# A change to a kernel

A Trainium2 kernel in raw Bass. Each change is traced through the code before it is run; then its result is given, and at the end why.

## The inputs

From the reference program:

~~~python
D_MODEL = 1024
BATCH = 1
SEQ = 1024
DEPTH = 1
CTX_LEN = 256
GRID_W = 64
D_MIX = D_MODEL
GLA_WIDTH = D_MIX // 2
CONV_WIDTH = D_MIX // 4
POOL_WIDTH = D_MIX - GLA_WIDTH - CONV_WIDTH
GLA_HEADS = 4
GLA_DV = GLA_WIDTH // GLA_HEADS
GLA_DK = GLA_DV // 2
GLA_KEY_WIDTH = GLA_HEADS * GLA_DK
GATE_RANK = 16
GATE_TAU = 16.0
CHUNK = 64
CONV_K = 3
CONV_HEADS = 4
POOL_WINDOWS = (2, 4, 8, 16)
POOL_GROUP = POOL_WIDTH // len(POOL_WINDOWS)
D_FF = 4 * D_MODEL
N_MOD = 6
EPS = 1e-6
Q_OFF = 0
K_OFF = Q_OFF + GLA_KEY_WIDTH
V_OFF = K_OFF + GLA_KEY_WIDTH
G_OFF = V_OFF + GLA_WIDTH
R_OFF = G_OFF + 2 * GATE_RANK
CB_OFF = R_OFF + GLA_WIDTH
CC_OFF = CB_OFF + CONV_WIDTH
CH_OFF = CC_OFF + CONV_WIDTH
P_OFF = CH_OFF + CONV_WIDTH
IN_COLS = P_OFF + POOL_WIDTH
kernel_name = 'hybrid_gla_conv_pool_dit_trunk'
_drawn_inputs = setup_inputs
def setup_inputs(seed: int = 0) -> dict:
    key = jax.random.key(seed)
    ks = jax.random.split(key, 20)
    f32 = jnp.float32
    nrm = lambda k, shape, s: jax.random.normal(k, shape, f32) * s
    return {
        'x': nrm(ks[0], (BATCH, SEQ, D_MODEL), 1.0),
        'c': nrm(ks[1], (BATCH, D_MODEL), 1.0),
        'ctx': nrm(ks[2], (BATCH, CTX_LEN, D_MODEL), 1.0),
        'c_ctx': nrm(ks[3], (D_MODEL,), 1.0),
        'w_mod': nrm(ks[4], (DEPTH, D_MODEL, N_MOD * D_MODEL), 0.5 * D_MODEL ** -0.5),
        'b_mod': nrm(ks[5], (DEPTH, N_MOD * D_MODEL), 0.02),
        'norm1_w': 1.0 + nrm(ks[6], (DEPTH, D_MODEL), 0.02),
        'norm2_w': 1.0 + nrm(ks[7], (DEPTH, D_MODEL), 0.02),
        'w_in': nrm(ks[8], (DEPTH, D_MODEL, IN_COLS), D_MODEL ** -0.5),
        'gla_gate_w': nrm(ks[9], (DEPTH, 2, GATE_RANK, GLA_KEY_WIDTH), GATE_RANK ** -0.5),
        'gla_gate_b': jax.random.uniform(ks[10], (DEPTH, 2, GLA_KEY_WIDTH), f32, 1.0, 5.0),
        'gla_norm_w': 1.0 + nrm(ks[11], (DEPTH, GLA_DV), 0.02),
        'conv_w': nrm(ks[12], (DEPTH, CONV_K, CONV_WIDTH), CONV_K ** -0.5),
        'pool_w': nrm(ks[13], (DEPTH, len(POOL_WINDOWS), POOL_GROUP, POOL_GROUP), POOL_GROUP ** -0.5),
        'pool_scale': 1.0 + nrm(ks[14], (DEPTH, POOL_WIDTH), 0.02),
        'w_out': nrm(ks[15], (DEPTH, D_MIX, D_MODEL), D_MIX ** -0.5),
        'w_mlp1': nrm(ks[16], (DEPTH, D_MODEL, D_FF), D_MODEL ** -0.5),
        'w_mlp2': nrm(ks[17], (DEPTH, D_FF, D_MODEL), D_FF ** -0.5),
        'final_norm_w': 1.0 + nrm(ks[18], (D_MODEL,), 0.02),
    }
def setup_inputs(seed=0):
    import zlib
    import numpy as np
    out = dict(_drawn_inputs(seed))
    spreads = {}
    factors = {'norm1_w': 6.302,
     'norm2_w': 41.263,
     'gla_gate_w': 2.749,
     'gla_norm_w': 64.0,
     'pool_scale': 64.0,
     'final_norm_w': 8.427,
     'ctx': 5.58,
     'c_ctx': 8.0,
     'gla_gate_b': 3.481}
    for name, (base, spread) in spreads.items():
        noise = np.random.default_rng([zlib.crc32(name.encode()), seed]).standard_normal(out[name].shape)
        drawn = base * np.exp(spread * noise) if base else spread * noise
        out[name] = __import__('jax').numpy.asarray(drawn.astype(out[name].dtype))
    for name, factor in factors.items():
        out[name] = (out[name] * factor).astype(out[name].dtype)
    return out
~~~

## The kernel

This version passes the check below. Parts that the changes do not touch are left out, as marked.

~~~python
from contextlib import ExitStack
import concourse.bass as bass
from concourse import mybir
F32 = mybir.dt.float32
F32R = mybir.dt.float32r
U8 = mybir.dt.uint8
U32 = mybir.dt.uint32
ALU = mybir.AluOpType
ACT = mybir.ActivationFunctionType
P = 128
D = 1024
KT = D // P
N = 1024
NC = 256
NA = N + NC
HALF = 512
HEADS, DK, DV = 4, 64, 128
CH = 64
# ... lines 19 to 23 left out
WINDOWS = (2, 4, 8, 16)
RANK = 16
# ... lines 26 to 28 left out
CK = D
KIB = 1024
# ... lines 31 to 45 left out
ACC_A, ACC_C, ACC_B = range(3)
PARTS = ((ACC_A, 0, 0, True), (ACC_C, 1, 1, True), (ACC_A, 0, 1, False), (ACC_C, 0, 1, False),
# ... lines 48 to 103 left out
for _g, _q in enumerate((36, 68)):
    put(_q // 8, _q % 8, "md", _g)
for _jobs in PLAN.values():
    _jobs.sort(key=lambda job: (job[0] != "O"))
# ... lines 108 to 124 stand in the diff
S_OF = {job: s for s, job in enumerate(SMALL)}
COLS = {}
_at = 0
for _name, _w in (("cc", 2 * KT), ("bmod", 6 * KT), ("n1", KT), ("n2", KT), ("fw", KT), ("gb", 4),
                  ("gnw", 1), ("cw", 6), ("ps", 2), ("eps", 1), ("one", 1),
                  ("ident", P), ("ones", P), ("inv", 2 * SEG), ("maskf", P), ("maskb", P), ("pw", 2 * P)):
    COLS[_name] = (_at, _at + _w)
    _at += _w
NSMALL = _at
NFIRST = COLS["inv"][0]
def hybrid_trunk(nc, wstream, wg_in, wm1, wm2, xt, ct, small_in, gw_in, out):
    ctx = ExitStack()
    with ctx:
        cursor = [(nc.sbuf_base + 63) // 64 * 64]
        def at(name, shape, dt, offset):
            return nc.alloc_sbuf_tensor_at(name, shape, dt, offset=offset)
# ... lines 141 to 146 left out
        raw = at("raw", [P, 2, KT, P], F32, raw_at)
        w_hi = at("w_hi", [P, 2, KT, P], F32R, w_hi_at)
        w_lo = at("w_lo", [P, 2, KT, P], F32R, w_lo_at)
# ... lines 150 to 156 stand in the diff
        shift_dif = at("shift_dif", [P, KP], F32, GAIN2)
        SMALL_AT = area(NSMALL * 4)
        small = at("small", [P, NSMALL], F32, SMALL_AT)
        def col(name, rows=P):
            a, b = COLS[name]
            return small[0:rows, a:b]
        def one_col(name, i, rows=slice(0, P)):
            return small[rows, COLS[name][0] + i:COLS[name][0] + i + 1]
        ident, ones = col("ident"), col("ones")
        silu_c = at("silu_c", [P, 2 * KT], F32, area(64))
        AB1 = area(KT * 16)
        ab1 = at("ab1", [P, KT, 4], F32, AB1)
# ... lines 169 to 185 left out
        ZB = area(16 * KIB)
# ... lines 187 to 190 left out
        ZT = area(16 * KIB)
        ZF = cursor[0]
        assert nc.sbuf_usable_end - ZF >= 18 * KIB, nc.sbuf_usable_end - ZF
        assert len({place % LINE for place in (raw_at, w_hi_at, w_lo_at, HA, STATE, EARLY, ZB)}) == 1
        xs = at("xs", [P, KT, NA], F32, ZB)
# ... lines 196 to 202 stand in the diff
        c_hi = at("c_hi", [P, KT, NC], F32R, ZT)
        c_lo = at("c_lo", [P, KT, NC], F32R, ZT + 8 * KIB)
# ... lines 205 to 274 left out
        main = ctx.enter_context(nc.psum_tensor("main", [P, 2, N], F32))
        ob = ctx.enter_context(nc.psum_tensor("ob", [P, N], F32))
        sm = ctx.enter_context(nc.psum_tensor("sm", [P, 2, HALF], F32))
        def sem(name):
            return ctx.enter_context(nc.semaphore(name))
        small_in_done = sem("small_loaded")
        masks_loaded = sem("masks_loaded")
        gw_loaded = sem("gw_loaded")
        gw_rounded = sem("gw_rounded")
# ... lines 284 to 291 stand in the diff
        x2_loaded = [sem("x2_loaded0"), sem("x2_loaded1")]
        out_stored = sem("out_stored")
# ... lines 294 to 296 left out
        hi_made = sem("hi_made")
        split_done = sem("split_done")
        tile_done = sem("tile_done")
        main_free = [sem("main_free0"), sem("main_free1")]
        ctx_free = [sem("ctx_free0"), sem("ctx_free1")]
        small_done = sem("small_done")
        small_free = [sem("small_free0"), sem("small_free1")]
        c_exp = sem("c_exp")
# ... lines 305 to 316 stand in the diff
        gate_log = sem("gate_log")
        gate_dif = sem("gate_dif")
# ... lines 319 to 409 left out
        def small_freed(s):
            return small_free[s % 2], s // 2 + 1
# ... lines 412 to 442 left out
        def h_set(j):
            if j in SUM_AT:
                return h_sum[j][:, 0, :, :], h_sum[j][:, 1, :, :]
            half, ks = {0: (0, slice(0, KP)), 5: (0, slice(KP, KT)), 3: (1, slice(KP, KT))}[j]
            return h_hi[half][:, ks, :], h_lo[half][:, ks, :]
        def hid_bank(acc, odd):
# ... lines 449 to 457 stand in the diff
        def product_bank(s, acc, q):
            return bank(((2, 0, 4), (6, 4, 0))[s][acc] + q)
# ... lines 460 to 464 left out
        block = ctx.enter_context(nc.Block())
        @block.sync
# ... lines 467 to 473 stand in the diff
                sp.dma_start(raw[:, t % 2, :, :].rearrange("p k c -> p (k c)"), wstream[t]).then_inc(raw_loaded[t % 2], 16)
            def load_mod(n):
                if n >= 2:
                    sp.wait_ge(mod_taken, n - 1)
# ... lines 478 to 495 stand in the diff
            loads += [(KT * (t - 3) + 3, 1, load_tile, t) for t in range(4, T_OUT + 2)]
            for _, _, load, n in sorted(loads, key=lambda x: (x[0], x[1], x[3])):
                load(n)
            sp.wait_ge(o_done, 2 * HEADS)
            sp.dma_start(X[:, 0:4, :], xt[0:4].rearrange("k p n -> p k n")).then_inc(x2_loaded[0], 16)
# ... lines 501 to 610 left out
            for n, half in enumerate((1, 0)):
                cols = slice(half * HALF, (half + 1) * HALF)
# ... lines 613 to 620 left out
        def _(pool):
            link = chain(pool, pool_chain)
            pool.memset(silu_wide[:, :, :], 0.0).then_inc(wide_cleared, 1)
            pool.wait_ge(small_in_done, 16)
# ... lines 625 to 627 left out
            hi, lo = wg_parts[:, :, 0:2 * RANK], wg_parts[:, :, 2 * RANK:4 * RANK]
            link(pool.tensor_scalar(hi, wg[:, :, :], 1.0, None, ALU.mult))
            pool.tensor_tensor(lo, wg[:, :, :], hi.bitcast(F32), ALU.subtract).then_inc(wg_split, 1)
            def split(b, n, linked):
                pool.tensor_tensor(w_hi[:, b, :, :], raw[:, b, :, :], ones.unsqueeze(1).broadcast_to([P, KT, P]),
                                   ALU.mult).then_inc(linked, 1)
# ... lines 634 to 639 stand in the diff
                for i in (2, 3):
                    pool.wait_ge(*small_freed(S_OF[("u", h, i)]))
                for q in range(NCH - 1):
# ... lines 643 to 648 left out
                    pool.tensor_tensor(tst[DK:P, h % 2, c - 1, :], tst[DK:P, h % 2, c - 1, :], scaled_state[DK:P, :],
                                       ALU.add).then_inc(states_backward, 1)
# ... lines 651 to 739 left out
            for n, half in enumerate((1, 0)):
                cols = slice(half * HALF, (half + 1) * HALF)
# ... lines 742 to 745 left out
        def _(pe):
# ... lines 747 to 775 left out
            def squares_summed(acc_made, nth, s_out, half):
                pe.wait_ge(acc_made, KT + half)
                cols = slice(half * HALF, (half + 1) * HALF)
                pe.matmul(sm[:, half, :], ones, acc2[:, cols], start=True, stop=False)
                pe.wait_ge(sq_last, 2 * nth + half + 1)
                pe.matmul(sm[:, half, :], ones, sq2[:, cols], start=False, stop=True).then_inc(s_out, 1)
            def context_product(m, w_h, w_l, rows):
                for k in range(KT):
                    for w, x, begin, end in ((w_h, c_hi, k == 0, False), (w_h, c_lo, False, False),
                                             (w_l, c_hi, False, k == KT - 1)):
                        ins = pe.matmul(ob[0:rows, (m % 2) * HALF:(m % 2) * HALF + NC], w(k), x[:, k, :],
                                        start=begin, stop=end)
                return ins
            def modulation_rows(j):
# ... lines 790 to 799 stand in the diff
                s = S_OF[("turn", j)]
# ... lines 801 to 813 stand in the diff
            def sums_of(squares, halves, with_context, first, last):
                for half in halves:
                    ins = pe.matmul(main[:, 1, half * HALF:(half + 1) * HALF], ones, squares[:, half * HALF:(half + 1) * HALF],
                                    start=first, stop=last)
# ... lines 818 to 836 stand in the diff
                return s % 2
            def v_to_tokens(h, i):
# ... lines 839 to 844 left out
                ins.then_inc(small_done, 1)
# ... lines 846 to 869 left out
            def updates(h, n):
# ... lines 871 to 876 left out
                for q in range(4):
                    for r, b in enumerate(banks):
                        rows, c = slice(r * CH, (r + 1) * CH), chunks_of(n + r)[q]
# ... lines 880 to 883 left out
            def scores(h, i, d):
# ... lines 885 to 888 left out
                for q in range(4):
                    t = slice((4 * i + q) * P, (4 * i + q + 1) * P)
                    for e, b in enumerate(banks):
                        rows = slice(e * DK, (e + 1) * DK)
# ... lines 893 to 923 left out
            def mod_product(g):
# ... lines 925 to 928 left out
                ins.then_inc(small_done, 1)
            jobs = {"vt": v_to_tokens, "kt": k_to_tokens, "kc": kc_to_tokens, "cs": context_state, "u": updates,
                    "A": scores, "O": outputs, "ns": head_sums, "pl": pool_product, "md": mod_product}
            def gate_products(j):
# ... lines 933 to 940 left out
                pe.matmul(ob[:, (m % 2) * HALF:(m % 2) * HALF + NC], gw_parts[:, j, :], zsb[:, N:NA], start=True, stop=True)
                for half in range(2):
# ... lines 943 to 994 stand in the diff
                m = M_OF[name]
                pe.wait_ge(split_done, t + 1)
                if m <= M_OF["K1"]:
                    pe.wait_ge(*ctx_freed(m - 2))
                    context_product(m, lambda k: w_hi[:, t % 2, k, :], lambda k: w_lo[:, t % 2, k, :], P)
# ... lines 1000 to 1079 left out
            def hidden_products(i, odd, nth=3):
                for n, j in enumerate(HID_ORDER):
                    acc = PARTS[j][0]
# ... lines 1083 to 1100 left out
                    parts = h_set(j)
# ... lines 1102 to 1152 left out
            def last_sums(n, half):
                cols = slice(half * HALF, (half + 1) * HALF)
# ... lines 1155 to 1168 left out
        def _(act):
# ... lines 1170 to 1180 left out
            act.wait_ge(small_in_done, 16)
            act.activation(csig[:, :], col("cc"), ACT.Exp, scale=-1.0).then_inc(c_exp, 1)
            act.wait_ge(ctx_loaded, 16)
            def copy_rows(j):
                s = S_OF[("rows", j)]
# ... lines 1186 to 1198 stand in the diff
            log1(slice(HALF, N), main[:, 1, HALF:N])
            log1(slice(N, NA), ob[:, HALF:HALF + NC])
            act.wait_ge(rs1_made, 2)
            act.activation(rs1[:, HALF:NA], rs1[:, HALF:NA], ACT.Exp, scale=-0.5).then_inc(rs1_made, 1)
            act.wait_ge(sums1_done, 2)
            log1(slice(0, HALF), main[:, 1, 0:HALF])
            act.wait_ge(rs1_made, 4)
            act.activation(rs1[:, 0:HALF], rs1[:, 0:HALF], ACT.Exp, scale=-0.5).then_inc(rs1_made, 1)
            def weight_high(t):
                act.wait_ge(raw_loaded[t % 2], 16 * (t // 2 + 1))
                if t >= 2:
                    act.wait_ge(tile_done, stream_free(t - 2))
# ... lines 1211 to 1237 stand in the diff
                    act.activation(gw_parts[96:128, :, :], gw[96:128, :, :], ACT.Copy)
                    act.activation(gw_hi[64:96, :, :], gw[64:96, :, :], ACT.Copy).then_inc(gw_rounded, 1)
            def v_to_tokens(h, i):
                s = S_OF[("vt", h, i)]
                act.wait_ge(small_done, s + 1)
                if i < 2:
                    act.activation(vtok[:, 4 * i:4 * i + 4, h * DV:(h + 1) * DV],
                                   sm[:, s % 2, :].rearrange("p (t e) -> p t e", t=4), ACT.Copy).then_inc(small_free[s % 2], 1)
                else:
                    act.activation(vct0[:, h * DV:(h + 1) * DV], sm[:, s % 2, 0:DV], ACT.Copy)
                    act.activation(vct1[:, h * DV:(h + 1) * DV], sm[:, s % 2, DV:2 * DV], ACT.Copy).then_inc(small_free[s % 2], 1)
# ... lines 1249 to 1284 left out
            def outputs(h, i):
                if i == 1:
# ... lines 1287 to 1290 left out
                    act.activation(sqo[:, :], ob[:, :], ACT.Square).then_inc(sqo_made, 1)
            def head_sums(h, i):
                s = S_OF[("ns", h, i)]
                act.wait_ge(small_done, s + 1)
                half = slice(i * HALF, (i + 1) * HALF)
                rsqrt(rso[:, half], sm[:, s % 2, :], DV, rso_made, small_freed(s))
            def pool_product(i, half):
                s = S_OF[("pl", i, half)]
                act.wait_ge(small_done, s + 1)
                act.activation(ypool[:, i, half * HALF:(half + 1) * HALF], sm[:, s % 2, :], ACT.Copy,
                               scale=one_col("ps", i)).then_inc(small_free[s % 2], 1)
            jobs = {"vt": v_to_tokens, "kt": k_to_tokens, "kc": kc_to_tokens, "cs": context_state, "u": updates,
                    "mx": decay_states, "O": outputs,
# ... lines 1304 to 1310 stand in the diff
                act.activation(zsb[64:96, :], zsb[0:32, :].bitcast(F32), ACT.Copy).then_inc(z_copied, 1)
            def after_v(h, m):
                if h >= 1:
                    act.wait_ge(small_done, S_OF[("vt", h - 1, 2)] + 1)
                act.activation(vtmp[:, N:NA], ob[:, (m % 2) * HALF:(m % 2) * HALF + NC], ACT.Copy).then_inc(ctx_free[m % 2], 1)
                act.activation(vtmp[:, 0:N], main[:, m % 2, :], ACT.Copy).then_inc(main_free[m % 2], 1)
            def gates(j):
                m = M_OF[f"g{j}"]
                act.wait_ge(gate_min, j + 1)
                act.activation(t2[:, 0:N], main[:, m % 2, :], ACT.Abs, bias=one_col("gb", j)).then_inc(main_free[m % 2], 1)
                act.activation(t2[:, N:NA], ob[:, (m % 2) * HALF:(m % 2) * HALF + NC], ACT.Abs,
                               bias=one_col("gb", j)).then_inc(ctx_free[m % 2], 1)
# ... lines 1323 to 1389 left out
            def residual_squares(m0, acc_made, sq_made, nth, sums_done, rs_made, before, between, after):
                def square(i, b):
# ... lines 1392 to 1395 left out
                    if nth == 0:
                        act.activation(xg[:, :, bass.ds(i * 2 + b, 1), :],
                                       X[:, bass.ds(i * 2 + b, 1), :].rearrange("p k (h c) -> p h k c", h=2), ACT.Copy,
                                       scale=gain2[:, bass.ds(i * 2 + b, 1)]).then_inc(xg_made, 1)
# ... lines 1400 to 1402 left out
                def square_half(k, half, s_out):
                    cols = slice(half * HALF, (half + 1) * HALF)
                    act.activation(sq2[:, cols], X[:, k, cols], ACT.Square).then_inc(s_out, 1)
                def scale_half(k, half):
                    if nth == 0:
                        cols = slice(half * HALF, (half + 1) * HALF)
# ... lines 1409 to 1640 left out
            def scale_out(n, half):
                cols = slice(half * HALF, (half + 1) * HALF)
# ... lines 1643 to 1645 left out
            def last_rsqrt(n, half):
                act.wait_ge(sums3_done, n + 1)
                dst = rs2[:, half * HALF:(half + 1) * HALF]
                act.activation(dst, bank(2 + n), ACT.Ln, bias=col("eps"), scale=1.0 / D).then_inc(rs3_log, 1)
                act.wait_ge(rs3_log, n + 1)
                act.activation(bank(4 + n), dst, ACT.Exp, scale=-0.5).then_inc(rs3_made, 1)
                act.activation(dst, dst, ACT.Exp, scale=-0.5).then_inc(rs3_copied, 1)
# ... lines 1653 to 1659 left out
            scale_out(1, 0)
        @block.vector
# ... lines 1662 to 1667 stand in the diff
            tt(silu_c[:, :], csig[:, :], col("cc"), ALU.mult)
            dve.wait_ge(wide_cleared, 1)
            tt(silu_wide[:, :, 0:2], csig[:, :].rearrange("p (k v) -> p k v", v=2),
               col("cc").rearrange("p (k v) -> p k v", v=2), ALU.mult)
# ... lines 1672 to 1748 stand in the diff
            weight_low(1)
            dve.wait_ge(tile_done, 1)
            dve.tensor_copy(zsb[96:128, 0:N], main[32:64, 0, :])
            dve.tensor_copy(zsb[96:128, N:NA], ob[32:64, 0:NC])
            dve.wait_ge(z_copied, 1)
            tt(zsb[32:64, 0:N], main[0:32, 0, :], zsb[0:32, 0:N].bitcast(F32), ALU.subtract).then_inc(main_free[0], 1)
            tt(zsb[32:64, N:NA], ob[0:32, 0:NC], zsb[0:32, N:NA].bitcast(F32), ALU.subtract).then_inc(ctx_free[0], 1)
            def chain_states(h, part):
                if part == 0:
                    for i in (2, 3):
                        dve.wait_ge(*small_freed(S_OF[("u", h, i)]))
# ... lines 1760 to 1842 left out
            def after_p(i, m):
# ... lines 1844 to 1852 left out
                for r in range(2):
                    rows, w = slice(64 * r, 64 * r + 64), WINDOWS[2 * i + r]
# ... lines 1855 to 2062 left out
            def add_out(i, odd, n, acc, at, row, half):
                dve.wait_ge(hid_prod, i * NPART + (at + 1 - 2 * NPART))
                dve.wait_ge(y_copied, i * 3 + (-3 if n == 1 else -5 if n == 0 else -4))
                y = hid_block(odd, row, half)
                tt(y, y, hid_bank(acc, odd), ALU.add).then_inc(y_added, 1)
# ... lines 2068 to 2104 left out
            t_low(0, 0, 6)
            sum_low(3)
            w1_low(2, 5, 0)
# ... lines 2108 to 2118 stand in the diff
            t_low(1, 1, 4)
            t_low(1, 1, 6)
            third_out(2, 0)
# ... lines 2122 to 2162 left out
            def read(c, s, j, pairs=(0, 1)):
                acc, row, half, _ = PARTS[j]
                cols = slice(half * HALF, (half + 1) * HALF)
# ... lines 2166 to 2228 left out
            def scale_out(n, half, blocks):
                cols = slice(half * HALF, (half + 1) * HALF)
# ... lines 2231 to 2258 left out
    at = {}
# ... lines 2260 to 2263 left out
        at[name] = start
# ... lines 2265 to 2267 left out
        cols = slice(c * CK, (c + 1) * CK)
# ... lines 2269 to 2271 left out
    wm1 = w_mod[:, :2 * D].reshape(KT, P, 2, KT // 2, 2, P).transpose(3, 1, 0, 4, 2, 5).reshape(KT // 2, P, 4 * KT * P)
# ... lines 2273 to 2284 left out
    parts = {
        "cc": np.stack([by_feature(a["c"][0]), by_feature(a["c_ctx"])], axis=2),
        "bmod": by_feature(a["b_mod"][0]), "n1": by_feature(a["norm1_w"][0]), "n2": by_feature(a["norm2_w"][0]),
        "fw": by_feature(a["final_norm_w"]), "gb": a["gla_gate_b"][0].reshape(2, HEADS, DK).transpose(0, 2, 1).reshape(P, HEADS),
        "gnw": by_feature(a["gla_norm_w"][0]),
        "cw": a["conv_w"][0].reshape(3, 2, P).transpose(2, 1, 0),
# ... lines 2291 to 2296 left out
    small = np.zeros((P, NSMALL), np.float32)
    for name, (lo, hi) in COLS.items():
# ... lines 2299 to 2314 left out
~~~

## The check

Each version is built for the chip and then run in the instruction-level simulator with its race detector on. The run must end, and the outputs must be finite and agree with the reference within bounds. A version can fail by a data race, a semaphore race, a deadlock, NaN or inf, wrong values, a read of memory that it has not written, or a refusal by the build. The simulator fills memory that was never written with NaN and refuses most reads of bytes that still belong to an earlier tile.

## Change 1, to the kernel above

~~~diff
--- before.py
+++ after.py
@@ -108,17 +108,14 @@
 MIX_ORDER = [0, 1, 6, 7, 4, 2, 3, 5]
 GROUPS = 4
 ROWS = 32 * GROUPS
-SHIFTED_FIRST = 3
-FILL = (18, 2)
-SQ_ADDED = (1, 2, 3, 5, 6)
-COPY_AT = {0: 1, 2: 2, 4: 3}
+FILL = (9, 1)
 LOW_AT = 3
 H_ORDER = (4, 5, 6, 7, 0, 1, 2, 3)
 OUT_DVE = (6, 6)
 OUT_POOL = tuple(KT - _n for _n in OUT_DVE)
 OUT_ORDER = ((0, 1, 2, 6, 3, 7, 4, 5), (0, 1, 2, 3, 6, 4, 7, 5))
 BANKED = ("vt", "kt", "kc", "cs", "u", "A", "ns", "pl", "md")
-SMALL = [(_name, _j) for _j in range(KT // 2) for _name in ("rows", "turn")]
+SMALL = [(_name, _j) for _j in range(KT) for _name in ("rows", "turn")]
 for _t in range(NPROJ):
     for _s in range(KT):
         SMALL += [job for job in PLAN.get((_t, _s), ()) if job[0] in BANKED]
@@ -150,7 +147,7 @@
         HA = area(64 * KIB)
         a_hi = at("a_hi", [P, KT, N], F32R, HA)
         a_lo = at("a_lo", [P, KT, N], F32R, HA + 32 * KIB)
-        wmod = [at(f"wmod{j}", [P, KT, HALF], F32, HA + place * KIB) for j, place in enumerate((0, 32, 16, 48))]
+        wmod = [at(f"wmod{j}", [P, KT, 2 * P], F32, HA + (j % 2 * 32 + j // 2 * 8) * KIB) for j in range(KT)]
         mods = at("mods", [P, 4, KT], F32, area(KT * 16))
         GAIN2 = area(KT * 4)
         gain2 = at("gain2", [P, KT], F32, GAIN2)
@@ -196,7 +193,7 @@
         sq1 = at("sq1", [P, 2, NA], F32, ZA + 8 * KIB)
         acc1 = at("acc1", [P, NA], F32, ZA + 28 * KIB)
         rs1 = at("rs1", [P, NA], F32, ZF)
-        mrow = at("mrow", [ROWS, 2, HALF], F32, ZF + 5 * KIB)
+        mrow = at("mrow", [ROWS, 2, 2 * P], F32, ZF + 5 * KIB)
         silu_wide = at("silu_wide", [P, KT, 32], F32, ZE + 9 * KIB)
         fold = at("fold", [P, 2], F32, ZE + 10 * KIB)
         acc1b = at("acc1b", [P, NA], F32, ZA + 18 * KIB)
@@ -284,8 +281,7 @@
         gw_split = sem("gw_split")
         z_copied = sem("z_copied")
         wg_loaded = sem("wg_loaded")
-        wmod_loaded = [sem(f"wmod_loaded{j}") for j in range(KT // 2)]
-        x_loaded = [sem(f"x_loaded{k}") for k in range(KT)]
+        x_wmod_loaded = [sem(f"x_wmod_loaded{k}") for k in range(KT)]
         ctx_loaded = sem("ctx_loaded")
         raw_loaded = [sem("raw_loaded0"), sem("raw_loaded1")]
         mbuf_loaded = [sem("mbuf_loaded0"), sem("mbuf_loaded1")]
@@ -305,12 +301,14 @@
         c_ready = sem("c_ready")
         wide_cleared = sem("wide_cleared")
         x_scaled = sem("x_scaled")
-        ab_made = sem("ab_made")
         sq1_made = sem("sq1_made")
         acc1_made = sem("acc1_made")
+        sums1_read = sem("sums1_read")
         sums1_done = sem("sums1_done")
         rs1_made = sem("rs1_made")
-        h1_made = sem("h1_made")
+        c1_scaled = sem("c1_scaled")
+        c1_hi = sem("c1_hi")
+        c1_lo = sem("c1_lo")
         h1_hi = sem("h1_hi")
         h1_lo = sem("h1_lo")
         gate_min = sem("gate_min")
@@ -449,9 +447,10 @@
             return bank({ACC_A: 4 if odd else 5, ACC_B: 6, ACC_C: 7}[acc])
         def hid_block(odd, row, half):
             return hid[odd][:, row, half * HALF:(half + 1) * HALF]
-        SUM_FIRST = {0: acc1, 4: acc1b}
-        def sq_place(k):
-            return SQ_ADDED.index(k) if k in SQ_ADDED else len(SQ_ADDED)
+        def square_place(k):
+            return (acc1[:, :], acc1b[:, :], sq1[:, 0, :], sq1[:, 1, :], acc1[:, :], acc1b[:, :], sq1[:, 1, :], sq1[:, 0, :])[k]
+        def ab_ready(k):
+            return small_freed(S_OF[("turn", k)])
         def bank(n):
             return (main[:, n // 2, (n % 2) * HALF:(n % 2 + 1) * HALF] if n < 4 else
                     ob[:, (n - 4) * HALF:(n - 3) * HALF] if n < 6 else sm[:, n - 6, :])
@@ -467,7 +466,8 @@
         def _(sp):
             sp.dma_start(small[:, 0:NFIRST], small_in[:, 0:NFIRST]).then_inc(small_in_done, 16)
             def load_wmod(j):
-                sp.dma_start(wmod[j][:, :, :].rearrange("p k c -> p (k c)"), wm1[j]).then_inc(wmod_loaded[j], 16)
+                sp.dma_start(wmod[j][:, :, :], wm1[j // 2].rearrange("p (k j c) -> p k j c", j=2, c=2 * P)[:, :, j % 2, :]
+                             ).then_inc(x_wmod_loaded[j], 16)
             def load_tile(t):
                 if t >= 2:
                     sp.wait_ge(split_done, t - 1)
@@ -478,18 +478,19 @@
                 sp.dma_start(mbuf[:, n % 2, :], wm2[MODS_EARLY[n // KT], n % KT]).then_inc(mbuf_loaded[n % 2], 16)
             sp.dma_start(xs[:, :, N:NA], ct).then_inc(ctx_loaded, 16)
             for k in range(KT):
-                sp.dma_start(xs[:, k, 0:N], xt[k]).then_inc(x_loaded[k], 16)
+                sp.dma_start(xs[:, k, 0:N], xt[k]).then_inc(x_wmod_loaded[k], 16)
             load_wmod(0)
             sp.dma_start(wg[:, :, :].rearrange("p k c -> p (k c)"), wg_in).then_inc(wg_loaded, 16)
+            load_wmod(1)
             load_tile(0)
-            load_wmod(1)
-            load_wmod(2)
-            load_wmod(3)
+            for j in range(2, KT):
+                load_wmod(j)
             sp.dma_start(gw[:, :, :].rearrange("r h c -> r (h c)"), gw_in).then_inc(gw_loaded, 16)
             sp.dma_start(small[:, NFIRST:NSMALL], small_in[:, NFIRST:NSMALL]).then_inc(masks_loaded, 16)
             for t in range(1, 4):
                 load_tile(t)
             sp.wait_ge(h1_lo, KT)
+            sp.wait_ge(c1_lo, KT)
             slot = {n: KT * (j + 1) + 1 for j, part in enumerate(IN_GATES) for n in part}
             slot.update({n: q for q, n in MOD_SLOT.items()})
             loads = [(slot[max(n - 2, 0)], 0, load_mod, n) for n in range(2 * KT)]
@@ -634,6 +635,25 @@
                 pool.wait_ge(linked, n)
                 pool.tensor_tensor(w_lo[:, b, :, :], raw[:, b, :, :], w_hi[:, b, :, :].bitcast(F32),
                                    ALU.subtract).then_inc(split_done, 1)
+            def scale_context(k):
+                pool.tensor_tensor(xs[:, k, N:NA], xs[:, k, N:NA], rs1[:, N:NA], ALU.mult).then_inc(c1_scaled, 1)
+            def context_low(k):
+                pool.wait_ge(c1_hi, k + 1)
+                pool.tensor_tensor(c_lo[:, k, :], xs[:, k, N:NA], c_hi[:, k, :].bitcast(F32), ALU.subtract).then_inc(c1_lo, 1)
+            pool.wait_ge(rs1_made, 3)
+            scale_context(0)
+            scale_context(1)
+            pool.wait_ge(raw_loaded[0], 16)
+            pool.tensor_tensor(w_hi[:, 0, :, :], raw[:, 0, :, :], ones.unsqueeze(1).broadcast_to([P, KT, P]),
+                               ALU.mult).then_inc(hi_made, 1)
+            context_low(0)
+            pool.wait_ge(hi_made, 1)
+            pool.tensor_tensor(w_lo[:, 0, :, :], raw[:, 0, :, :], w_hi[:, 0, :, :].bitcast(F32),
+                               ALU.subtract).then_inc(split_done, 1)
+            for k in range(2, KT):
+                scale_context(k)
+                context_low(k - 1)
+            context_low(KT - 1)
             def backward_states(h):
                 if h <= 1:
                     pool.wait_ge(*((masks_made, 2), (pads_made, 2))[h])
@@ -790,10 +810,10 @@
                 s = S_OF[("rows", j)]
                 if s >= 2:
                     pe.wait_ge(*small_freed(s - 2))
-                pe.wait_ge(wmod_loaded[j], 16)
+                pe.wait_ge(x_wmod_loaded[j], 32)
                 for k in range(KT):
                     g = k % GROUPS
-                    ins = pe.matmul(sm[32 * g:32 * g + 32, s % 2, :], silu_wide[:, k, :], wmod[j][:, k, :],
+                    ins = pe.matmul(sm[32 * g:32 * g + 32, s % 2, 0:2 * P], silu_wide[:, k, :], wmod[j][:, k, :],
                                     start=(k < GROUPS), stop=(k >= KT - GROUPS))
                 ins.then_inc(small_done, 1)
             def modulation_turned(j):
@@ -801,13 +821,13 @@
                 if s >= 2:
                     pe.wait_ge(*small_freed(s - 2))
                 pe.wait_ge(*small_freed(S_OF[("rows", j)]))
-                for q in range(4):
+                for q in range(2):
                     ins = pe.matmul(sm[:, s % 2, 2 * q:2 * q + 2], mrow[:, j % 2, q * P:(q + 1) * P], fold[0:ROWS, :],
                                     start=True, stop=True)
                 ins.then_inc(small_done, 1)
             def keep_busy(count):
                 for _ in range(count):
-                    pe.matmul(sm[:, 0, 0:NFIRST], ones, small[:, 0:NFIRST], start=True, stop=True)
+                    pe.matmul(main[:, 0, 0:NFIRST], ones, small[:, 0:NFIRST], start=True, stop=True)
             pe.wait_ge(small_in_done, 16)
             keep_busy(FILL[0])
             pe.wait_ge(c_ready, 1)
@@ -818,19 +838,25 @@
                 if with_context:
                     ins = pe.matmul(ob[:, HALF:HALF + NC], ones, squares[:, N:NA], start=first, stop=last)
                 return ins
+            both_halves = (1, 0)
+            pe.wait_ge(sq1_made, 1)
+            sums_of(square_place(0), both_halves, True, True, False).then_inc(sums1_read, 1)
+            pe.wait_ge(sq1_made, 2)
+            sums_of(square_place(1), both_halves, True, False, False).then_inc(sums1_read, 1)
+            pe.wait_ge(acc1_made, 1)
+            sums_of(square_place(2), both_halves, True, False, False).then_inc(sums1_read, 1)
+            pe.wait_ge(acc1_made, 2)
+            sums_of(square_place(4), both_halves, True, False, False)
             pe.wait_ge(acc1_made, 3)
-            sums_of(acc1, (0, 1), True, True, False)
-            keep_busy(FILL[1])
-            pe.wait_ge(acc1_made, len(SQ_ADDED))
-            sums_of(acc1b, (1,), True, False, False)
-            pe.wait_ge(sq1_made, KT)
-            sums_of(sq1[:, (KT - 1) % 2, :], (1,), True, False, True).then_inc(sums1_done, 1)
-            sums_of(acc1b, (0,), False, False, False)
-            sums_of(sq1[:, (KT - 1) % 2, :], (0,), False, False, True).then_inc(sums1_done, 1)
+            sums_of(square_place(7), (1,), True, False, True).then_inc(sums1_done, 1)
+            pe.wait_ge(acc1_made, 4)
+            sums_of(square_place(7), (0,), False, False, True).then_inc(sums1_done, 1)
             modulation_rows(0)
             modulation_turned(0)
             modulation_rows(1)
+            keep_busy(FILL[1])
             modulation_turned(1)
+            keep_busy(FILL[1])
             def begin_small(job):
                 s = S_OF[job]
                 pe.wait_ge(*small_freed(s - 2))
@@ -943,52 +969,56 @@
                     ins = pe.matmul(main[:, m % 2, half * HALF:(half + 1) * HALF], gw_parts[:, j, :],
                                     zsb[:, half * HALF:(half + 1) * HALF], start=True, stop=True)
                 ins.then_inc(tile_done, 1)
-            def first_product_of(k, m, rows, parts):
+            def first_product_of(k, m, rows, parts, first=True, last=True):
                 for n, (w, x, c) in enumerate(parts):
-                    begin, end = k == 0 and n == 0, k == KT - 1 and n == len(parts) - 1
+                    begin, end = first and k == 0 and n == 0, last and k == KT - 1 and n == len(parts) - 1
                     for half in range(2):
                         pe.matmul(main[rows, m, half * HALF:(half + 1) * HALF], w,
                                   x[:, k, half * HALF:(half + 1) * HALF], start=begin, stop=end)
                     ins = pe.matmul(ob[rows, m * HALF:m * HALF + NC], w, c[:, k, :], start=begin, stop=end)
                 return ins
             def gate_part(k):
-                pe.wait_ge(h1_lo, k + 1)
                 wide, narrow = slice(0, 4 * RANK), slice(0, 2 * RANK)
                 both, hi = wg_parts[:, k, :], wg_parts[:, k, 0:2 * RANK]
-                if k < KT - 1:
-                    first_product_of(k, 0, wide, [(both, a_hi, c_hi)])
+                def highs():
+                    return first_product_of(k, 0, wide, [(both, a_hi, c_hi)])
+                def lows():
+                    pe.wait_ge(h1_lo, k + 1)
+                    pe.wait_ge(c1_lo, k + 1)
                     for half in range(2):
                         pe.matmul(main[narrow, 0, half * HALF:(half + 1) * HALF], hi,
                                   a_lo[:, k, half * HALF:(half + 1) * HALF], start=False, stop=False)
                     pe.matmul(ob[narrow, 0:NC], hi, c_lo[:, k, :], start=False, stop=False)
+                pe.wait_ge(h1_hi, k + 1)
+                pe.wait_ge(c1_hi, k + 1)
+                if k < KT - 1:
+                    highs()
+                    lows()
                 else:
-                    for half in range(2):
-                        pe.matmul(main[narrow, 0, half * HALF:(half + 1) * HALF], hi,
-                                  a_lo[:, k, half * HALF:(half + 1) * HALF], start=False, stop=False)
-                    pe.matmul(ob[narrow, 0:NC], hi, c_lo[:, k, :], start=False, stop=False)
-                    first_product_of(k, 0, wide, [(both, a_hi, c_hi)]).then_inc(tile_done, 1)
+                    lows()
+                    highs().then_inc(tile_done, 1)
             def value_part(k):
                 if k == 0:
+                    pe.wait_ge(hi_made, 1)
+                first_product_of(k, 1, slice(0, P), [(w_hi[:, 0, k, :], a_hi, c_hi), (w_hi[:, 0, k, :], a_lo, c_lo)], last=False)
+                if k == 0:
                     pe.wait_ge(split_done, 1)
-                ins = first_product_of(k, 1, slice(0, P), [(w_hi[:, 0, k, :], a_hi, c_hi), (w_hi[:, 0, k, :], a_lo, c_lo),
-                                                           (w_lo[:, 0, k, :], a_hi, c_hi)])
+                ins = first_product_of(k, 1, slice(0, P), [(w_lo[:, 0, k, :], a_hi, c_hi)], first=False)
                 if k == KT - 1:
                     ins.then_inc(tile_done, 1)
             pe.wait_ge(wg_split, 1)
             gate_part(0)
+            modulation_rows(2)
             value_part(0)
-            modulation_rows(2)
-            gate_part(1)
             modulation_turned(2)
-            value_part(1)
-            modulation_rows(3)
-            gate_part(2)
-            value_part(2)
-            modulation_turned(3)
-            for k in range(3, KT):
+            for k in range(1, KT - 1):
+                if k + 2 < KT:
+                    modulation_rows(k + 2)
                 gate_part(k)
-                if k >= 4:
-                    value_part(k - 1)
+                if k + 2 < KT:
+                    modulation_turned(k + 2)
+                value_part(k)
+            gate_part(KT - 1)
             value_part(KT - 1)
             gate_products(0)
             for t, name in enumerate(PROJ[1:], 1):
@@ -1186,13 +1216,14 @@
                 act.wait_ge(small_done, s + 1)
                 if j >= 2:
                     act.wait_ge(small_done, S_OF[("turn", j - 2)] + 1)
-                act.activation(mrow[:, j % 2, :], sm[0:ROWS, s % 2, :], ACT.Copy).then_inc(small_free[s % 2], 1)
+                act.activation(mrow[:, j % 2, :], sm[0:ROWS, s % 2, 0:2 * P], ACT.Copy).then_inc(small_free[s % 2], 1)
             for k in range(KT):
-                act.wait_ge(x_loaded[k], 16)
-                if k in SQ_ADDED[2:] + (KT - 1,):
-                    act.wait_ge(acc1_made, sq_place(k) - 1)
-                act.activation(SUM_FIRST[k][:, :] if k in SUM_FIRST else sq1[:, sq_place(k) % 2, :], xs[:, k, :],
-                               ACT.Square).then_inc(sq1_made, 1)
+                act.wait_ge(x_wmod_loaded[k], 16)
+                if k in (4, 5, 7):
+                    act.wait_ge(sums1_read, {4: 1, 5: 2, 7: 3}[k])
+                elif k == 6:
+                    act.wait_ge(acc1_made, 1)
+                act.activation(square_place(k), xs[:, k, :], ACT.Square).then_inc(sq1_made, 1)
             def log1(cols, src):
                 act.activation(rs1[:, cols], src, ACT.Ln, bias=col("eps"), scale=1.0 / D).then_inc(rs1_made, 1)
             act.wait_ge(sums1_done, 1)
@@ -1211,27 +1242,26 @@
                 if t >= 1:
                     act.wait_ge(split_done, t)
                 act.activation(w_hi[:, t % 2, :, :], raw[:, t % 2, :, :], ACT.Copy).then_inc(hi_made, 1)
-            weight_high(0)
-            copy_rows(0)
             for k in range(KT):
-                act.wait_ge(x_scaled, k + 3 if k < 2 else k + 4)
-                act.wait_ge(ab_made, k // 2 + 1)
+                act.wait_ge(*ab_ready(k))
                 if k == 0:
-                    act.activation(a_hi[:, k, :], xs[:, k, 0:N], ACT.Identity, bias=ab1[:, k, 0:1], scale=ab1[:, k, 2:3])
-                    act.activation(c_hi[:, k, :], xs[:, k, N:NA], ACT.Identity, bias=ab1[:, k, 1:2],
-                                   scale=ab1[:, k, 3:4]).then_inc(h1_hi, 1)
-                elif k < SHIFTED_FIRST:
-                    act.activation(xs[:, k, 0:N], xs[:, k, 0:N], ACT.Identity, bias=ab1[:, k, 0:1], scale=ab1[:, k, 2:3])
-                    act.activation(xs[:, k, N:NA], xs[:, k, N:NA], ACT.Identity, bias=ab1[:, k, 1:2],
-                                   scale=ab1[:, k, 3:4]).then_inc(h1_made, 1)
-                    act.wait_ge(h1_made, k)
-                    act.activation(a_hi[:, k, :], xs[:, k, 0:N], ACT.Copy)
-                    act.activation(c_hi[:, k, :], xs[:, k, N:NA], ACT.Copy).then_inc(h1_hi, 1)
+                    for half in (1, 0):
+                        cols = slice(half * HALF, (half + 1) * HALF)
+                        act.wait_ge(x_scaled, 2 - half)
+                        ins = act.activation(a_hi[:, k, cols], xs[:, k, cols], ACT.Identity, bias=ab1[:, k, 0:1],
+                                             scale=ab1[:, k, 2:3])
+                        if half == 1:
+                            copy_rows(1)
+                    ins.then_inc(h1_hi, 1)
                 else:
-                    act.activation(a_hi[:, k, :], xs[:, k, 0:N], ACT.Identity, bias=ab1[:, k, 0:1])
-                    act.activation(c_hi[:, k, :], xs[:, k, N:NA], ACT.Identity, bias=ab1[:, k, 1:2]).then_inc(h1_hi, 1)
-                if k in COPY_AT:
-                    copy_rows(COPY_AT[k])
+                    act.wait_ge(x_scaled, k + 3)
+                    act.activation(a_hi[:, k, :], xs[:, k, 0:N], ACT.Identity, bias=ab1[:, k, 0:1]).then_inc(h1_hi, 1)
+                act.wait_ge(c1_scaled, k + 1)
+                act.activation(c_hi[:, k, :], xs[:, k, N:NA], ACT.Identity, bias=ab1[:, k, 1:2], scale=ab1[:, k, 3:4])
+                act.activation(xs[:, k, N:NA], xs[:, k, N:NA], ACT.Identity, bias=ab1[:, k, 1:2],
+                               scale=ab1[:, k, 3:4]).then_inc(c1_hi, 1)
+                if k + 2 < KT:
+                    copy_rows(k + 2)
                 if k == 4:
                     act.wait_ge(gw_loaded, 16)
                     act.activation(gw_parts[0:64, :, :], gw[0:64, :, :], ACT.Copy)
@@ -1304,7 +1334,8 @@
                     "ns": head_sums, "pl": pool_product}
             def after_g():
                 act.wait_ge(tile_done, 1)
-                act.wait_ge(x_scaled, KT + 3)
+                act.wait_ge(x_scaled, KT + 2)
+                act.wait_ge(c1_scaled, KT)
                 act.activation(zsb[0:32, 0:N], main[0:32, 0, :], ACT.Copy)
                 act.activation(zsb[0:32, N:NA], ob[0:32, 0:NC], ACT.Copy).then_inc(z_copied, 1)
                 act.wait_ge(z_copied, 1)
@@ -1662,6 +1693,8 @@
         def _(dve):
             link = chain(dve, dve_chain)
             tt, ts, stt = dve.tensor_tensor, dve.tensor_scalar, dve.scalar_tensor_tensor
+            dve.wait_ge(small_in_done, 16)
+            ts(mods[:, 0, :], small[:, COLS["bmod"][0] + KT:COLS["bmod"][0] + 2 * KT], 1.0, None, ALU.add)
             dve.wait_ge(c_exp, 1)
             link(ts(csig[:, :], csig[:, :], 1.0, None, ALU.add))
             link(dve.reciprocal(csig[:, :], csig[:, :]))
@@ -1672,77 +1705,54 @@
             link(tt(fold[:, :], ident[:, 0:2], ident[:, 32:34], ALU.add))
             link(tt(fold[:, :], fold[:, :], ident[:, 64:66], ALU.add))
             tt(fold[:, :], fold[:, :], ident[:, 96:98], ALU.add).then_inc(c_ready, 1)
-            def modulation(j):
-                s = S_OF[("turn", j)]
+            def modulation(k):
+                s = S_OF[("turn", k)]
                 dve.wait_ge(small_done, s + 1)
-                for q in range(2):
-                    i = 2 * j + q
-                    ts(ab1[:, i, 0:2], sm[:, s % 2, 4 * q:4 * q + 2], one_col("bmod", i), None, ALU.add)
-                    ins = ts(ab1[:, i, 2:4], sm[:, s % 2, 4 * q + 2:4 * q + 4], one_col("bmod", KT + i), 1.0, ALU.add, ALU.add)
-                ins.then_inc(small_free[s % 2], 1)
-                dve.wait_ge(*small_freed(s))
-                ts(ab1[:, 2 * j, 2:4], ab1[:, 2 * j, 2:4], one_col("n1", 2 * j), None, ALU.mult)
-                ts(ab1[:, 2 * j + 1, 2:4], ab1[:, 2 * j + 1, 2:4], one_col("n1", 2 * j + 1), None, ALU.mult).then_inc(ab_made, 1)
-                dve.wait_ge(ab_made, j + 1)
-            for n, k in enumerate(SQ_ADDED):
-                dve.wait_ge(sq1_made, k + 1)
-                acc = acc1 if k < 4 else acc1b
-                tt(acc[:, :], acc[:, :], sq1[:, n % 2, :], ALU.add).then_inc(acc1_made, 1)
-                dve.wait_ge(acc1_made, n + 1)
+                ts(ab1[:, k, 2:4], sm[:, s % 2, 2:4], mods[:, 0, k:k + 1], one_col("n1", k), ALU.add, ALU.mult)
+                ts(ab1[:, k, 0:2], sm[:, s % 2, 0:2], one_col("bmod", k), None, ALU.add).then_inc(small_free[s % 2], 1)
+                dve.wait_ge(*ab_ready(k))
+            dve.wait_ge(sq1_made, 4)
+            tt(square_place(2), square_place(2), square_place(3), ALU.add).then_inc(acc1_made, 1)
+            dve.wait_ge(sq1_made, 6)
+            tt(square_place(4), square_place(4), square_place(5), ALU.add).then_inc(acc1_made, 1)
+            dve.wait_ge(sq1_made, 8)
+            for cols in (slice(HALF, NA), slice(0, HALF)):
+                tt(square_place(7)[:, cols], square_place(7)[:, cols], square_place(6)[:, cols], ALU.add).then_inc(acc1_made, 1)
             def low1(k):
                 dve.wait_ge(h1_hi, k + 1)
-                dve.wait_ge(small_done, S_OF[("rows", 1 if k < KT // 2 else 3)] + 1)
-                if k < SHIFTED_FIRST:
-                    h1 = sq1[:, 0, :] if k == 0 else xs[:, k, :]
-                    if k == 0:
-                        dve.wait_ge(x_scaled, 5)
-                    tt(a_lo[:, k, :], h1[:, 0:N], a_hi[:, k, :].bitcast(F32), ALU.subtract)
-                    tt(c_lo[:, k, :], h1[:, N:NA], c_hi[:, k, :].bitcast(F32), ALU.subtract).then_inc(h1_lo, 1)
+                dve.wait_ge(small_done, S_OF[("rows", k // 2 * 2 + 1)] + 1)
+                if k == 0:
+                    dve.wait_ge(x_scaled, 3)
+                    tt(a_lo[:, k, :], sq1[:, 0, 0:N], a_hi[:, k, :].bitcast(F32), ALU.subtract).then_inc(h1_lo, 1)
                 else:
                     stt(out=a_lo[:, k, :], in0=xs[:, k, 0:N], scalar=ab1[:, k, 0:1], in1=a_hi[:, k, :].bitcast(F32),
-                        op0=ALU.add, op1=ALU.subtract)
-                    stt(out=c_lo[:, k, :], in0=xs[:, k, N:NA], scalar=ab1[:, k, 1:2], in1=c_hi[:, k, :].bitcast(F32),
                         op0=ALU.add, op1=ALU.subtract).then_inc(h1_lo, 1)
-            def scale_part(k, cols):
-                return tt(xs[:, k, cols], xs[:, k, cols], rs1[:, cols], ALU.mult)
             def scale1(k):
-                if k < SHIFTED_FIRST:
-                    scale_part(k, slice(0, NA)).then_inc(x_scaled, 1)
-                else:
-                    stt(out=xs[:, k, 0:N], in0=xs[:, k, 0:N], scalar=ab1[:, k, 2:3], in1=rs1[:, 0:N], op0=ALU.mult, op1=ALU.mult)
-                    stt(out=xs[:, k, N:NA], in0=xs[:, k, N:NA], scalar=ab1[:, k, 3:4], in1=rs1[:, N:NA], op0=ALU.mult,
-                        op1=ALU.mult).then_inc(x_scaled, 1)
+                stt(out=xs[:, k, 0:N], in0=xs[:, k, 0:N], scalar=ab1[:, k, 2:3], in1=rs1[:, 0:N], op0=ALU.mult,
+                    op1=ALU.mult).then_inc(x_scaled, 1)
             def weight_low(t):
                 dve.wait_ge(hi_made, t + 1)
                 tt(w_lo[:, t % 2, :, :], raw[:, t % 2, :, :], w_hi[:, t % 2, :, :].bitcast(F32),
                    ALU.subtract).then_inc(split_done, 1)
-            dve.wait_ge(rs1_made, 3)
-            for k in range(2):
-                scale_part(k, slice(HALF, NA)).then_inc(x_scaled, 1)
-            dve.wait_ge(rs1_made, 5)
-            for k in range(2):
-                scale_part(k, slice(0, HALF)).then_inc(x_scaled, 1)
-            weight_low(0)
-            modulation(0)
-            dve.wait_ge(x_scaled, 3)
-            ts(sq1[:, 0, 0:N], xs[:, 0, 0:N], ab1[:, 0, 2:3], ab1[:, 0, 0:1], ALU.mult, ALU.add)
-            ts(sq1[:, 0, N:NA], xs[:, 0, N:NA], ab1[:, 0, 3:4], ab1[:, 0, 1:2], ALU.mult, ALU.add).then_inc(x_scaled, 1)
+            s = S_OF[("rows", 0)]
+            dve.wait_ge(small_done, s + 1)
+            dve.tensor_copy(mrow[:, 0, :], sm[0:ROWS, s % 2, 0:2 * P]).then_inc(small_free[s % 2], 1)
+            for half in (1, 0):
+                cols = slice(half * HALF, (half + 1) * HALF)
+                dve.wait_ge(rs1_made, 5 - 2 * half)
+                tt(xs[:, 0, cols], xs[:, 0, cols], rs1[:, cols], ALU.mult).then_inc(x_scaled, 1)
+                if half == 1:
+                    modulation(0)
+            dve.wait_ge(x_scaled, 2)
+            ts(sq1[:, 0, 0:N], xs[:, 0, 0:N], ab1[:, 0, 2:3], ab1[:, 0, 0:1], ALU.mult, ALU.add).then_inc(x_scaled, 1)
             low1(0)
-            scale1(2)
-            modulation(1)
-            low1(1)
-            scale1(3)
-            low1(2)
-            modulation(2)
-            scale1(4)
-            low1(3)
-            scale1(5)
-            low1(4)
-            modulation(3)
-            scale1(6)
-            low1(5)
-            scale1(7)
-            low1(6)
+            for k in range(1, KT):
+                modulation(k)
+                scale1(k)
+                if k < 3:
+                    low1(k)
+                elif k > 3:
+                    low1(k - 1)
             dve.wait_ge(gw_rounded, 1)
             tt(gw_parts[64:96, :, :], gw[64:96, :, :], gw_hi[64:96, :, :].bitcast(F32), ALU.subtract).then_inc(gw_split, 1)
             low1(KT - 1)
@@ -2108,11 +2118,11 @@
             for j in T_ORDER[:2]:
                 t_low(1, 1, j)
             w1_low(2, 6, 0)
-            add_out(2, 0, 1, ACC_A, 4, 1, 1)
             for n in (1, 2, 3):
                 t_made(1, 1, n, "plain")
             t_low(1, 1, 1)
             t_low(1, 1, 2)
+            add_out(2, 0, 1, ACC_A, 4, 1, 1)
             w1_low(3, 0, 1)
             t_made(1, 1, 4, "plain")
             t_low(1, 1, 5)
~~~

### Trace

**Step 1. The hunks in order.**
- Constants: FILL is (9, 1). SMALL has 16 leading jobs, rows j = 2j (bank `sm[:,0]`) and turn j = 2j+1 (bank `sm[:,1]`).
- wmod becomes eight 8 KiB tiles over a_hi/a_lo. mrow shrinks.
- Semaphores: `x_loaded` and `wmod_loaded` merge into `x_wmod_loaded[k]`. `sums1_read`, `c1_scaled`, `c1_hi`, `c1_lo` are new. `ab_made` and `h1_made` are removed.
- `square_place` rotates acc1, acc1b, sq1.
- SP: split wmod loads on the shared semaphores, and one more wait on c1_lo.
- Pool: context scaling and low parts, and the split of weight tile 0.
- PE: narrower rows, two turns, keep_busy into `main[:,0]`, a new sum order, hi/lo waits, a new interleave.
- ACT: squares, a_hi, c_hi, row copies, after_g.
- DVE: mods, modulation(k), three square adds, mrow 0, low1/scale1, and `add_out` moved later.

**Step 2. Layout of wmod.** wm1 is laid out (pair, p, k, b, shift/scale, c). `"p (k j c) -> p k j c"` with c = 256 and index j%2 gives feature block j: shift in columns 0:128, scale in 128:256. The turn q = 0, 1 writes sm columns 0:2 and 2:4, and modulation reads exactly those. `mods[:, 0, k]` holds bmod scale + 1, written after `small_in_done`; the linked DVE operations follow it before any read. Values: (scale + b + 1)·n1, as before.

**Step 3. Do a_hi/a_lo overwrite wmod still being read?** wmod0 is at HA+0 (a_hi 0, 1), wmod1 at HA+32 KiB (a_lo 0, 1), wmod6 at HA+24 KiB (a_hi 6, 7), wmod7 over a_lo 6, 7. ACT writes a_hi[k] after `ab_ready(k)`, so turn k and therefore rows k are done. DVE writes a_lo[k] after small_done of rows `k // 2 * 2 + 1`: rows 1 for k=0, rows 5 for k=4, rows 7 for k=7. Those waits cover every overlap.

**Step 4. Squares.** Places: acc1, acc1b, sq0, sq1, acc1, acc1b, sq1, sq0. ACT waits sums1_read 1 for k=4, 2 for k=5, acc1_made 1 for k=6, sums1_read 3 for k=7. DVE adds 3 into 2, 5 into 4, 6 into 7 in two column ranges. PE sums places 0, 1, 2, 4, then 7 by halves at acc1_made 3 and 4. Each bank has one start and one stop. All eight squares are counted once.

**Step 5. Row/turn handshake.** DVE frees rows 0 (small_free[0]=1), ACT frees rows 1 to 7. ACT's rows 1 copy waits for small_done of rows 1, which PE issues only after the rows 0 free, so those increments are ordered. Turn 1 waits for turn 0's free by modulation(0), which needs only rs1_made 3 before it. Could the interleave deadlock? Trip k=1: PE does rows 3 (needs rows 2 copied, ACT after c_hi 0), then gate 1 needs low1(1), which needs modulation(1). Trip k=3: rows 5, then gate 3 needs low1(3), which sits behind modulation(4); turn 4 was issued at k=2. k=5: low1(5) sits behind modulation(6), turn 6 issued at k=4. k=6: low1(6) needs turn 7, issued at k=5, and rows 7. No cycle among the printed lines.

**Step 6. x_scaled.** Two halves give 1 and 2, sq1 gives 3, scale1(k) gives k+3, last 10 = KT+2. ACT's waits of k+3 and KT+2 agree. Reuse of sq1 place 0 follows rs1_made 5, hence sums1_done 2.

**Step 7. Context path.** Pool scales `xs[:,k,N:NA]` after rs1_made 3; ACT waits c1_scaled k+1, writes c_hi then xs, increments c1_hi; Pool waits c1_hi k+1 and writes c_lo. PE waits c1_hi and c1_lo. The context columns are disjoint from DVE's 0:N. after_g waits c1_scaled 8; the DVE zsb copies follow tile_done 1, which PE reaches only past c1_lo 8.

**Step 8. Weight tile 0.** Pool increments hi_made to 1 and split_done to 1. ACT's weight_high(1) waits split_done 1, and DVE's weight_low(1) waits hi_made 2. PE waits hi_made 1 for the w_hi products and split_done 1 for w_lo. Start comes once at k=0, stop once at k=7.

**Step 9. keep_busy.** NFIRST = 359 columns, inside one bank. `main[:,0]` has no reader before gate_part(0) starts it anew on the same PE. Banks 2, 3 and ob hold the statistics and are untouched.

**Step 10. The shared load semaphore.** SP issues `xt[k]` with `.then_inc(x_wmod_loaded[k], 16)` and later `load_wmod(j)` with `.then_inc(x_wmod_loaded[j], 16)`. Between them on SP stands no wait at all: small, ct, x0 to x7, wmod0, wg, wmod1, tile 0, wmod2 and so on. PE waits for 32, which needs both loads. ACT waits `act.wait_ge(x_wmod_loaded[k], 16)` and then reads `xs[:, k, :]`. Is 16 proof that x k landed? For k=0, x0 and wmod0 may be in flight together. Sixteen engines post +1 each for either load; 10 from x0 and 6 from wmod0 also make 16. "DMA: Bandwidth & Descriptors" in the Trainium skill says completion is not FIFO per issuing engine and warns that two DMAs in flight on one semaphore can pass such a wait before the earlier data has landed. For k=7, x7 is issued before wmod0 and wmod7 much later, yet still no wait orders them. Before the change each load had its own semaphore.

**Step 11. Does another wait close it?** ACT's only earlier load waits are small_in_done and ctx_loaded; ct is another DMA and orders neither x nor wmod. For k=4 to 7 the sums1_read/acc1_made waits concern earlier squares, not this x. The SP queue never waits for x before load_wmod. Nothing closes it. In the printed kernel, tile loads that reuse raw_loaded wait on split_done first, which is the missing kind of ordering here.

**Step 12. The moved add_out.** It now follows t_made(1,1,1..3) and two t_low calls. Their waits are mostly left out, so a cycle cannot be shown or excluded.

**Step 13. Weighing.** The arithmetic, aliases and handshakes of the new front part close. The open fault is the ACT wait for 16 on a semaphore that two unordered DMAs increment, met at the first square. The forecast is a semaphore race. What remains in doubt is whether the detector treats loads of one queue as ordered, and the unseen lines of step 12.

Verdict before the run: it fails with a semaphore race (chance of passing: 36 in 100).

### Result

The version failed with a semaphore race.

~~~text
SemaphoreRace: Activation (I-5848) waits for semaphore $107 x_wmod_loaded0 >= 16, which can be met by SP (I-201) (incremented it to 16) and also by SP (I-209) (incremented it to 32): on hardware the wait may pass after either.
~~~

## Trying a fix

Step 10 found it: in the message, I-201 is the load of x 0, which brings `x_wmod_loaded0` to 16, and I-209 is that of wmod 0, which brings it to 32. The repair can place each wmod increment after x's 16; an SP wait in `load_wmod` does so for all eight pairs.

~~~diff
--- before.py
+++ after.py
@@ -467,4 +467,5 @@
             sp.dma_start(small[:, 0:NFIRST], small_in[:, 0:NFIRST]).then_inc(small_in_done, 16)
             def load_wmod(j):
+                sp.wait_ge(x_wmod_loaded[j], 16)
                 sp.dma_start(wmod[j][:, :, :], wm1[j // 2].rearrange("p (k j c) -> p k j c", j=2, c=2 * P)[:, :, j % 2, :]
                              ).then_inc(x_wmod_loaded[j], 16)
~~~

SP now issues wmod j only once x j has all 16 increments, so the increments up to 32 come after those that the wait of ACT counts, and the wait of PE for 32 still counts both loads. No cycle arises: every x load is issued before the first `load_wmod`, and none waits for an engine. The counts and the space are unchanged. What remains is a second fault hidden so far, above all at the moved `add_out`. Chance of passing: 79 in 100.

The patched version passed the check.

The run confirms the repair: no race is reported and the moved `add_out` passes; it was not run on a chip. The patch cures the fault: wmod j is issued only once x j has landed, so 16 can come only from x. It gives up the overlap of those two loads; `wg`, tile 0 and the later loads stand behind the new waits of SP. Printed reuses of `raw_loaded` and `mbuf_loaded` already wait first.

## Why change 1 failed

The deciding rule is that, where two DMAs increment one semaphore, an increment which a `wait_ge` for a count did not count is safe when it is ordered after the wait, or after the increments that the wait counted; it races when it is ordered after neither. Here the increments of wmod j were ordered after neither. The kernel before the change gave each load its own semaphore, `x_loaded[k]` or `wmod_loaded[j]`. On a chip ACT could square bytes of x that have not landed, by the skill page's account of shared semaphores; this was not run.

The trace in hindsight. The forecast was right. Step 10 decided it, with the right pair, the right ACT wait and a partial-count example (10 + 6 = 16) that agrees with the engine arithmetic; step 11 looked for a closing wait. Step 11's "ACT's only earlier load waits" rests partly on left-out lines at ACT's start, and step 12 rests on left-out waits around `add_out`. The result settles step 13's doubt: for the wait of ACT, the checker does not take the increments of these two loads of one queue as ordered. The patched version keeps the moved `add_out`, so step 12's doubt of a cycle is closed in the simulator.

To carry over. When a change merges the semaphores of two DMA loads and a wait still names the first load's count alone, not the total of both, check that the second load is issued only after the first load's full count has arrived, or after every wait on that count has passed; issue from one queue gives neither order.
